# A change to a kernel

A Trainium2 kernel in Tile. Each change is traced through the code before it is run; then its result is given, and at the end why.

## The inputs

From the reference program:

~~~python
D_MODEL = 1024
BATCH = 1
SEQ = 256
DEPTH = 2
GRID_W = 64
CTX_LEN = 256
N_EVEN = (DEPTH + 1) // 2
N_ODD = DEPTH // 2
EPS = 1e-6
A_CH = D_MODEL // 2
CONV_K = 31
B_CH = D_MODEL // 2
B_HEADS = 8
B_HD = B_CH // B_HEADS
CHUNK = 128
IN_E = 2 * A_CH + 2 * B_CH
QK_NOPE = 128
QK_ROPE = 64
V_HD = 128
MLA_HEADS = D_MODEL // V_HD
Q_RANK = 384
KV_RANK = 256
IN_O = Q_RANK + KV_RANK + QK_ROPE
ROPE_AXIS = QK_ROPE // 2
ROPE_FREQS = ROPE_AXIS // 2
ROPE_BASE = 10000.0
Q_BLOCK = 128
ATTN_SCALE = (QK_NOPE + QK_ROPE) ** -0.5
D_FF = 2816
N_EXPERTS = 8
TOP_K = 2
D_EXPERT = 3584
kernel_name = 'hybrid_conv_gmlp_mla_moe_dit'
_drawn_inputs = setup_inputs
def setup_inputs(seed: int = 0) -> dict:
    key = jax.random.key(seed)
    ks = iter(jax.random.split(key, 64))
    def nrm(shape, s=1.0):
        return jax.random.normal(next(ks), shape, jnp.float32) * s
    def gain(shape):
        return 1.0 + nrm(shape, 0.02)
    D = D_MODEL
    return {
        'x': nrm((BATCH, SEQ, D)),
        'c': nrm((BATCH, D)),
        'ctx': nrm((BATCH, CTX_LEN, D)),
        'c_ctx': nrm((D,)),
        'w_ada': nrm((DEPTH, D, 6 * D), 0.5 * D ** -0.5),
        'b_ada': nrm((DEPTH, 6 * D), 0.02),
        'norm_g': gain((DEPTH, 2, D)),
        'e_w_in': nrm((N_EVEN, D, IN_E), D ** -0.5),
        'e_conv_w': nrm((N_EVEN, CONV_K, A_CH), CONV_K ** -0.5),
        'e_conv_b': nrm((N_EVEN, A_CH), 0.02),
        'e_ln_a_g': gain((N_EVEN, A_CH)),
        'e_ln_a_b': nrm((N_EVEN, A_CH), 0.02),
        'e_ln_v_g': gain((N_EVEN, B_CH)),
        'e_ln_v_b': nrm((N_EVEN, B_CH), 0.02),
        'e_w_s': nrm((N_EVEN, B_HEADS, CHUNK, CHUNK), CHUNK ** -0.5),
        'e_b_s': gain((N_EVEN, B_HEADS, CHUNK)),
        'e_w_out': nrm((N_EVEN, A_CH + B_CH, D), (A_CH + B_CH) ** -0.5),
        'e_ffn_w1': nrm((N_EVEN, D, D_FF), D ** -0.5),
        'e_ffn_w3': nrm((N_EVEN, D, D_FF), D ** -0.5),
        'e_ffn_w2': nrm((N_EVEN, D_FF, D), D_FF ** -0.5),
        'o_w_in': nrm((N_ODD, D, IN_O), D ** -0.5),
        'o_g_q': gain((N_ODD, Q_RANK)),
        'o_g_kv': gain((N_ODD, KV_RANK)),
        'o_w_uq': nrm((N_ODD, Q_RANK, MLA_HEADS * (QK_NOPE + QK_ROPE)), Q_RANK ** -0.5),
        'o_w_ukv': nrm((N_ODD, KV_RANK, MLA_HEADS * (QK_NOPE + V_HD)), KV_RANK ** -0.5),
        'o_w_o': nrm((N_ODD, MLA_HEADS * V_HD, D), (MLA_HEADS * V_HD) ** -0.5),
        'o_router': nrm((N_ODD, D, N_EXPERTS), D ** -0.5),
        'o_exp_w1': nrm((N_ODD, N_EXPERTS, D, D_EXPERT), D ** -0.5),
        'o_exp_w3': nrm((N_ODD, N_EXPERTS, D, D_EXPERT), D ** -0.5),
        'o_exp_w2': nrm((N_ODD, N_EXPERTS, D_EXPERT, D), D_EXPERT ** -0.5),
        'final_g': gain((D,)),
    }
def setup_inputs(seed=0):
    import zlib
    import numpy as np
    out = dict(_drawn_inputs(seed))
    spreads = {}
    factors = {'ctx': 2.992,
     'norm_g': 3.029,
     'e_conv_b': 8.0,
     'e_ln_a_g': 22.596,
     'e_ln_a_b': 25.029,
     'e_ln_v_g': 8.0,
     'e_ln_v_b': 8.0,
     'e_b_s': 8.0,
     'o_g_q': 8.0,
     'o_g_kv': 8.0,
     'final_g': 19.71}
    for name, (base, spread) in spreads.items():
        noise = np.random.default_rng([zlib.crc32(name.encode()), seed]).standard_normal(out[name].shape)
        drawn = base * np.exp(spread * noise) if base else spread * noise
        out[name] = __import__('jax').numpy.asarray(drawn.astype(out[name].dtype))
    for name, factor in factors.items():
        out[name] = (out[name] * factor).astype(out[name].dtype)
    return out
~~~

## The kernel

This version passes the check below. Parts that the changes do not touch are left out, as marked.

~~~python
from contextlib import ExitStack
import numpy as np
import concourse.bacc as bacc
import concourse.bass as bass
import concourse.tile as tile
from concourse import mybir
from concourse.bass_utils import run_bass_kernel_spmd
from concourse._compat import with_exitstack
F32 = mybir.dt.float32
F32R = mybir.dt.float32r
I32 = mybir.dt.int32
AF = mybir.ActivationFunctionType
ALU = mybir.AluOpType
AX = mybir.AxisListType
PSUM = bass.MemoryType.PSUM
P = 128
D = 1024
KD = D // P
TX = 256
T = 512
EPS = 1e-6
CONV_K = 31
PADW = TX + CONV_K - 1
GRID_W = 64
N_FF = 22
FF_CUT = (0, 8, 15, 22)
HEADS = 8
ATTN_SCALE = 192 ** -0.5
N_EXP = 8
D_EXP = 3584
N_J = D_EXP // 512
CAP = P
# ... lines 33 to 39 stand in the diff
_CST = {}
_at = 0
for _n, _w in (("ident", 128), ("tri", 128), ("iota", 128), ("lt", 64), ("cos", 256), ("sin", 256)):
    _CST[_n] = (_at, _w)
    _at += _w
N_CST = _at
class Stream:
    def __init__(self, nc, pool, specs, loads_ahead, splits_ahead):
        self.nc, self.pool = nc, pool
        self.specs = specs
        self.loads_ahead, self.splits_ahead = loads_ahead, splits_ahead
        self.raws = {}
        self.order = []
        for s in specs:
            if s[1] not in self.order:
                self.order.append(s[1])
        self.pos = {k: i for i, k in enumerate(self.order)}
        self.last = {}
# ... lines 58 to 74 stand in the diff
        while self.split < min(n, len(self.specs)):
            name, key, _, off, size, exact = self.specs[self.split]
# ... lines 77 to 100 stand in the diff
        off = 0
        for name, size in parts:
            specs.append((name, key, src, off, size, exact))
            off += size
# ... lines 105 to 147 stand in the diff
            chunk(("e13", e, j, h), w["e13"][e, j, h], [(f"e13_{e}_{j}_{4 * h + k}", 1024) for k in range(4)])
        for e2, j2 in steps[i - 1 : i] if i else ():
            chunk(("e2", e2, j2), w["e2"][e2, j2], [(f"e2_{e2}_{j2}_{f}", 1024) for f in range(4)])
# ... lines 151 to 154 left out
def trunk(ctx: ExitStack, tc, w, out, taps=None):
    nc = tc.nc
    taps = taps or {}
    const = ctx.enter_context(tc.tile_pool(name="const", bufs=1))
    wp = ctx.enter_context(tc.tile_pool(name="wp", bufs=4))
    ps = ctx.enter_context(tc.tile_pool(name="ps", bufs=1, space=PSUM))
    tmp = ctx.enter_context(tc.tile_pool(name="tmp", bufs=5))
    small = ctx.enter_context(tc.tile_pool(name="small", bufs=2))
    n_mm = [0]
    def bank(kind="mm"):
        if kind == "mm":
            i = n_mm[0] % 6
            n_mm[0] += 1
            kind = "A" if i < 4 else "B"
        bufs = {"A": 4, "B": 2, "C": 2}[kind]
        return ps.tile([P, 512], F32, tag=kind, bufs=bufs, name=f"bank{kind}")
    def scratch(dtype=F32):
        return tmp.tile([P, T], dtype, tag="tmp", name="scratch")
    def mm3(acc, wh, wl, ah, al, first, last):
        nc.tensor.matmul(acc, wh, ah, start=first, stop=False)
        nc.tensor.matmul(acc, wh, al, start=False, stop=False)
        nc.tensor.matmul(acc, wl, ah, start=False, stop=last)
    def hilo(hi, lo, src):
        nc.scalar.copy(hi, src)
        nc.vector.tensor_sub(lo, src, hi.bitcast(F32))
# ... lines 180 to 197 stand in the diff
        return cst[:, _CST[n][0] : _CST[n][0] + _CST[n][1]]
    ident = cst_("ident")
    eps = const.tile([P, 1], F32, name="eps")
    nc.vector.memset(eps, EPS)
    ones = const.tile([P, P], F32, name="ones")
# ... lines 203 to 206 left out
    adaT = const.tile([P, 2, 12, 4, 2], F32, name="adaT")
    gsc = const.tile([P, 2, 2, KD, 2], F32, name="gsc")
    ng = prm_("ng").rearrange("p (l s k r) -> p l s k r", l=2, s=2, k=KD)
    bada = prm_("bada").rearrange("p (l c b r) -> p l c b r", l=2, c=12, b=4)
    idle = const.tile([P, 1], F32, name="idle")
    def shift(l, s, k, r):
        return adaT[:, l, 6 * s + k // 2, k % 2, r : r + 1]
    def gain(l, s, k, r):
        return gsc[:, l, s, k, r : r + 1]
    def gated(l, s, k, r):
        return adaT[:, l, 6 * s + 4 + k // 4, k % 4, r : r + 1]
# ... lines 218 to 224 stand in the diff
                for q in range(4):
                    nc.tensor.matmul(acc[32 * q : 32 * q + 32, :], cs[:, 2 * q + i, :], wt[:, 2 * q + i, :],
# ... lines 227 to 272 stand in the diff
        cut = KD - 3
        for k in range(cut):
            for m in range(4):
                wh, wl = parts[m]
                mm3(accs[m][:, :n_tok], wh[:, k * P : (k + 1) * P], wl[:, k * P : (k + 1) * P], hi(k), lo(k), k == 0, False)
        for m in range(4):
            for k in range(cut, KD):
                wh, wl = parts[m]
                mm3(accs[m][:, :n_tok], wh[:, k * P : (k + 1) * P], wl[:, k * P : (k + 1) * P], hi(k), lo(k), False, k == KD - 1)
            yield m, accs[m]
    def one(name, hi, lo, n_tok, nk=KD):
        acc = bank()
        wh, wl = ws.get(name)
        for k in range(nk):
            mm3(acc[:, :n_tok], wh[:, k * P : (k + 1) * P], wl[:, k * P : (k + 1) * P], hi(k), lo(k), k == 0, k == nk - 1)
# ... lines 288 to 301 stand in the diff
            nc.vector.scalar_tensor_tensor(out=xT[:, k, c], in0=acc[:, c], scalar=gated(0, s, k, r),
                                           in1=xT[:, k, c], op0=ALU.mult, op1=ALU.add)
# ... lines 304 to 309 stand in the diff
    def quads():
        return [hq.tile([P, 4, T], F32R, tag="hq", name="hq") for _ in range(4)]
    def operand():
        h = quads()
        return (lambda k: h[k // 4][:, k % 4, :]), (lambda k: h[2 + k // 4][:, k % 4, :])
# ... lines 315 to 330 stand in the diff
        def tap_step(m, j):
            o, i = pair(cv[:, m, :]), pad[:, m, :, j : j + TX]
            if j == 0:
                nc.vector.tensor_scalar(out=o, in0=i, scalar1=cw[:, m, 0:1], scalar2=prm_("cb")[:, m : m + 1],
                                        op0=ALU.mult, op1=ALU.add)
            else:
                nc.vector.scalar_tensor_tensor(out=o, in0=i, scalar=cw[:, m, j : j + 1], in1=o,
                                               op0=ALU.mult, op1=ALU.add)
        def glu(m, val, gate):
# ... lines 340 to 362 stand in the diff
            got[m] = one(f"win1{m}", hi, lo, T)
            if m % 2:
                glu(2 + m // 2, got[m - 1], got[m])
# ... lines 366 to 368 left out
        for q in range(4):
            wh, wl = ws.get(f"winv{q}")
# ... lines 371 to 404 left out
        for m in range(4):
            sacc = bank()
            for t in range(4):
                for hd in (2 * m, 2 * m + 1):
                    o = 64 * (hd % 2)
                    nc.tensor.matmul(sacc[o : o + 64, t * P : (t + 1) * P], vs[t][:, hd * 64 : (hd + 1) * 64],
                                     ws_t[:, hd, :], start=True, stop=True, tile_position=(0, o))
            s = scratch()
            bb = bc[:, 2, m * P : (m + 1) * P].unsqueeze(1).to_broadcast([P, 4, P])
            nc.vector.tensor_add(s.rearrange("p (c i) -> p c i", c=4), sacc.rearrange("p (c i) -> p c i", c=4), bb)
# ... lines 415 to 423 stand in the diff
                m = 2 * (q % 2) + mm
                for k in range(4):
                    c = slice((mm * 4 + k) * P, (mm * 4 + k + 1) * P)
                    mm3(accs[m], wh[:, c], wl[:, c], y[which][:, k, :], y[2 + which][:, k, :],
                        first and k == 0, last and k == 3)
        oacc = [bank() for _ in range(4)]
        for q in range(2):
            wout_part(oacc, 0, q, 0, True, False)
# ... lines 432 to 447 stand in the diff
            a = scratch()
            nc.scalar.activation(a, n, AF.Silu, bias=prm_("lab")[:, m : m + 1], scale=prm_("lag")[:, m : m + 1])
            hilo(y[1][:, m, :], y[3][:, m, :], a)
        st = Sum(T)
        ready_for(AF.Sqrt)
        for g in range(2):
            if g == 1:
                oacc = [bank() for _ in range(4)]
                for q in range(2):
                    wout_part(oacc, 1, q, 0, True, False)
            for q in range(2, 4):
                wout_part(oacc, g, q, 1, False, True)
                for m in (2 * (q % 2), 2 * (q % 2) + 1):
                    residual(4 * g + m, oacc[m], 0)
                    st.square(xT[:, 4 * g + m, :])
# ... lines 463 to 471 stand in the diff
        def act(i, a1, a3):
            s = scratch()
            nc.scalar.activation(s, a1, AF.Silu)
# ... lines 475 to 477 left out
        st = Sum(T)
        for t in range(3):
# ... lines 480 to 494 left out
            for m in range(KD):
                acc = one(f"f2_{t}_{m}", lambda k: gh[:, k, :], lambda k: gl[:, k, :], T, f1 - f0)
# ... lines 497 to 508 stand in the diff
    kpe_h = lp.tile([P, T], F32R, name="kpe_h")
    kpe_l = lp.tile([P, T], F32R, name="kpe_l")
    kvn_h = lp.tile([P, 2, T], F32R, name="kvn_h")
    kvn_l = lp.tile([P, 2, T], F32R, name="kvn_l")
# ... lines 513 to 521 left out
    with tc.tile_pool(name="latent", bufs=1, side="left", reuse_waits="tile") as lt:
        kvl = lt.tile([P, 2, T], F32, name="kvl")
        ql = lt.tile([P, 3, TX], F32, name="ql")
        skv, sq = Sum(T), Sum(TX)
        for m, acc in four_outer([f"owkv{m}" for m in range(4)], hi, lo):
# ... lines 527 to 545 left out
                    nc.vector.scalar_tensor_tensor(out=n, in0=kvl[:, i, :], scalar=prm_("gkv")[:, i : i + 1], in1=rkv,
                                                   op0=ALU.mult, op1=ALU.mult)
# ... lines 548 to 551 left out
            nc.vector.scalar_tensor_tensor(out=n, in0=ql[:, m, :], scalar=prm_("gq")[:, m : m + 1], in1=rq,
                                           op0=ALU.mult, op1=ALU.mult)
            hilo(qn_h[:, m, :], qn_l[:, m, :], n)
    left.close()
    ap = left.enter_context(tc.tile_pool(name="att", bufs=2, side="left", reuse_waits="tile"))
# ... lines 557 to 562 stand in the diff
            for k in range(3):
                c = slice((b * 3 + k) * P, (b * 3 + k + 1) * P)
# ... lines 565 to 568 left out
        wh, wl = ws.get(f"qr{p}")
        acc = bank()
# ... lines 571 to 574 left out
        r = scratch()[:, :TX]
        rope(r, acc[:, :TX], acc[:, TX:])
# ... lines 577 to 593 stand in the diff
    def scores(p, q_h, q_l, r_h, r_l, ks):
        probs = []
        for b in range(2):
            k_h, k_l = ks[b]
# ... lines 598 to 617 left out
        wh, wl = ws.get(f"v{p}")
# ... lines 619 to 652 left out
    st = Sum(TX)
    ready_for(AF.Sqrt)
    for m in range(KD):
        acc = one(f"wo{m}", lambda k: o_h[:, k, :], lambda k: o_l[:, k, :], TX)
# ... lines 657 to 662 left out
    rt = prm_("rt").rearrange("p (k e) -> p k e", k=KD)
    mo = left.enter_context(tc.tile_pool(name="moe", bufs=1, side="left", reuse_waits="tile"))
    tok_h = mo.tile([P, 2, D], F32R, name="tok_h")
    tok_l = mo.tile([P, 2, D], F32R, name="tok_l")
    pos = mo.tile([P, 2, N_EXP], F32, name="pos")
    gate = mo.tile([P, 2, N_EXP], F32, name="gate")
    count = mo.tile([P, 1], I32, name="count")
    iota = cst_("iota")
    rstd = st.rstd(D)
    with tc.tile_pool(name="route", bufs=1, side="right", reuse_waits="tile") as rp:
# ... lines 673 to 694 stand in the diff
        eq = rp.tile([P, 2, N_EXP, N_EXP], F32, name="eq")
        nc.vector.tensor_tensor(out=gt, in0=other, in1=mine, op=ALU.is_gt)
        nc.vector.tensor_tensor(out=eq, in0=other, in1=mine, op=ALU.is_equal)
# ... lines 698 to 704 stand in the diff
        for t in range(2):
            nc.tensor.matmul(pacc[:, t * 8 : t * 8 + 8], cst_("tri"), mask[:, t, :], start=True, stop=(t == 0))
# ... lines 707 to 710 left out
        nc.vector.tensor_scalar(out=off, in0=mask, scalar1=-4096.0, scalar2=4096.0, op0=ALU.mult, op1=ALU.add)
        nc.vector.tensor_add(pos, off, pacc[:, :16].rearrange("p (t e) -> p t e", t=2))
# ... lines 713 to 727 stand in the diff
                                    op0=ALU.add, op1=ALU.is_equal)
        else:
            nc.vector.tensor_scalar(out=dst, in0=iota, scalar1=pos[:, t, e : e + 1], scalar2=None, op0=ALU.is_equal)
    def add_back(kp, acc):
        for k in (2 * kp, 2 * kp + 1):
            nc.vector.scalar_tensor_tensor(out=x1[:, k, :], in0=acc[:, (k % 2) * TX : (k % 2 + 1) * TX],
                                           scalar=gated(1, 1, k, 0), in1=x1[:, k, :], op0=ALU.mult, op1=ALU.add)
    with tc.tile_pool(name="exp", bufs=2, side="right", reuse_waits="tile") as ep:
# ... lines 736 to 744 stand in the diff
                acc = bank("C")
                c = slice(k * P, (k + 1) * P)
# ... lines 747 to 753 left out
        def transpose_hots(ep_):
            tp = bank("C")
            for i in range(2):
                for t in range(2):
# ... lines 758 to 770 stand in the diff
            s = slice((e % 2) * CAP, (e % 2 + 1) * CAP)
            for k in range(KD):
                wh, wl = ws.get(f"e13_{e}_{j}_{k}")
# ... lines 774 to 819 left out
        def scatter(e, y_h, y_l):
            for kp in range(4):
                acc = bank("C")
                for k in (2 * kp, 2 * kp + 1):
                    o = acc[:, (k % 2) * TX : (k % 2 + 1) * TX]
                    c = slice(k * P, (k + 1) * P)
# ... lines 826 to 831 stand in the diff
            g = up(e, j)
            if ready:
                scatter(*ready)
                ready = None
            if i:
# ... lines 837 to 859 stand in the diff
    def bank(tag):
        return ps.tile([P, 512], F32, tag=tag, bufs={"A": 4, "B": 2, "C": 2}[tag], name="over")
    with tc.tile_pool(name="over", bufs=1, side="right") as op:
        for e in range(N_EXP):
            G = op.tile([P, 2, CAP], F32, tag="G", name="G")
            GT = op.tile([P, TX], F32, tag="GT", name="GT")
            tp = bank("C")
# ... lines 867 to 873 left out
            gs = op.tile([P, 1], F32, tag="gs", name="gs")
# ... lines 875 to 887 left out
                    raw = wp.tile([P, 4096], F32, tag="raw", name="raw")
# ... lines 889 to 903 left out
                raw = wp.tile([P, 4096], F32, tag="raw", name="raw")
# ... lines 905 to 929 left out
    cst = np.zeros((P, N_CST), np.float32)
    put = lambda n, v: cst.__setitem__((slice(None), slice(_CST[n][0], _CST[n][0] + _CST[n][1])), v)
# ... lines 932 to 942 left out
def _tiles(wt, cols):
    wt = wt[:, cols] if cols is not None else wt
    k, n = wt.shape[0] // P, wt.shape[1] // P
    return wt.reshape(k, P, n, P).transpose(1, 2, 0, 3).reshape(P, -1)
# ... lines 947 to 949 left out
def layouts(x, c, ctx, c_ctx, w_ada, b_ada, norm_g, e_w_in, e_conv_w, e_conv_b, e_ln_a_g, e_ln_a_b, e_ln_v_g, e_ln_v_b,
# ... lines 951 to 954 left out
    def put(n, v):
        prm[:, _PRM[n][0] : _PRM[n][0] + _PRM[n][1]] = v.reshape(P, -1)
    put("cc", np.stack([_cols(c[0]), _cols(c_ctx)], 2))
    sel = np.zeros((P, 2), np.float32)
# ... lines 959 to 964 left out
    put("bada", np.repeat(_cols(b_ada)[:, :, js], 2, -1))
    put("cw", _cols(e_conv_w[0]).transpose(0, 2, 1))
# ... lines 967 to 973 stand in the diff
    bs = np.repeat(e_b_s[0].reshape(4, 2, 1, P), 64, 2).transpose(1, 2, 0, 3).reshape(P, 512)
    a["bc"] = np.stack([np.broadcast_to(e_ln_v_g[0], (P, 512)), np.broadcast_to(e_ln_v_b[0], (P, 512)), bs], 1)
# ... lines 976 to 998 left out
    prs = []
    for p in range(4):
        h0, h1 = 2 * p, 2 * p + 1
        q = o_w_uq[0]
        n0, n1 = h0 * 192 + np.arange(128), h1 * 192 + np.arange(128)
        r0, r1 = h0 * 192 + 128, h1 * 192 + 128
        rp = np.concatenate([r0 + np.arange(64), r1 + np.arange(64), r0 + sw, r1 + sw])
# ... lines 1006 to 1013 stand in the diff
    a["e13"] = w13.transpose(0, 5, 2, 4, 3, 1, 6).reshape(N_EXP, N_J, 2, P, 4096)
    a["e2"] = o_exp_w2[0].reshape(N_EXP, N_J, 4, P, D).transpose(0, 1, 3, 2, 4).reshape(N_EXP, N_J, P, 4096)
    return {k: np.ascontiguousarray(v) for k, v in a.items()}
def kernel(**inputs):
    arrays = layouts(**{k: np.asarray(v) for k, v in inputs.items()})
    nc = bacc.Bacc("TRN2", target_bir_lowering=False, num_devices=1, dynamic_dma_scratch_size=1024)
    w = {k: nc.dram_tensor(k, v.shape, mybir.dt.from_np(v.dtype), kind="ExternalInput").ap() for k, v in arrays.items()}
    out = nc.dram_tensor("out", (P, KD, TX), F32, kind="ExternalOutput").ap()
    with tile.TileContext(nc) as tc:
        trunk(tc, w, out)
    r = run_bass_kernel_spmd(nc, [arrays], core_ids=[0])
    got = r.results[0]["out"]
    return np.ascontiguousarray(got.transpose(2, 1, 0)).reshape(1, TX, D)
~~~

## The check

Each version is built for the chip and then run in the instruction-level simulator with its race detector on. The run must end, and the outputs must be finite and agree with the reference within bounds. A version can fail by a data race, a semaphore race, a deadlock, NaN or inf, wrong values, a read of memory that it has not written, or a refusal by the build. The simulator fills memory that was never written with NaN and refuses most reads of bytes that still belong to an earlier tile. Tile gives a tile its slot at its first write; tiles of one tag take their slots in the order in which the code first writes them, while other ready work may be reordered; a deadlock over slots is found when the kernel is built.

## Change 1, to the kernel above

~~~diff
--- before.py
+++ after.py
@@ -33,7 +33,7 @@
 _PRM = {}
 _at = 0
 for _n, _w in (("cc", 16), ("sel", 2), ("ng", 64), ("bada", 192), ("cw", 4 * CONV_K), ("cb", 4), ("lag", 4), ("lab", 4),
-               ("gq", 3), ("gkv", 2), ("fg", 8), ("rt", 64)):
+               ("gq", 3), ("gkv", 2), ("fg", 8), ("rt", 256), ("sel8", 8)):
     _PRM[_n] = (_at, _w)
     _at += _w
 N_PRM = _at
@@ -58,17 +58,20 @@
         for i, s in enumerate(specs):
             self.last[s[1]] = i
         self.src = {s[1]: s[2] for s in specs}
+        self.at = {s[0]: i for i, s in enumerate(specs)}
         self.loaded = 0
         self.split = 0
         self.done = {}
-        self.i = 0
     def load_to(self, n):
         while self.loaded < min(n, len(self.order)):
             key = self.order[self.loaded]
             src = self.src[key]
             w = src.shape[1]
             raw = self.pool.tile([P, 4096], F32, tag="raw", name=f"raw{self.loaded}")
-            self.nc.sync.dma_start(raw[:, :w], src)
+            n = 4 if self.loaded == len(self.order) - 1 else 1
+            for i in range(n):
+                c = slice(i * w // n, (i + 1) * w // n)
+                self.nc.sync.dma_start(raw[:, c], src[:, c])
             self.raws[key] = raw
             self.loaded += 1
     def split_to(self, n):
@@ -77,24 +80,21 @@
             self.load_to(self.pos[key] + 1)
             raw = self.raws[key][:, off : off + size]
             if exact:
-                self.done[self.split] = raw
+                self.done[name] = raw
             else:
                 wh = self.pool.tile([P, 1024], F32R, tag="wh", name=f"wh{self.split}")
                 wl = self.pool.tile([P, 1024], F32R, tag="wl", name=f"wl{self.split}")
                 self.nc.scalar.copy(wh[:, :size], raw)
                 self.nc.vector.tensor_sub(wl[:, :size], raw, wh[:, :size].bitcast(F32))
-                self.done[self.split] = (wh, wl)
+                self.done[name] = (wh, wl)
             if self.last[key] == self.split:
                 del self.raws[key]
             self.split += 1
     def get(self, name):
-        want, key = self.specs[self.i][:2]
-        assert want == name, (want, name)
-        self.load_to(self.pos[key] + 1 + self.loads_ahead)
-        self.split_to(self.i + 1 + self.splits_ahead)
-        got = self.done.pop(self.i)
-        self.i += 1
-        return got
+        i = self.at[name]
+        self.load_to(self.pos[self.specs[i][1]] + 1 + self.loads_ahead)
+        self.split_to(i + 1 + self.splits_ahead)
+        return self.done.pop(name)
 def weight_order(w):
     specs = []
     def chunk(key, src, parts, exact=False):
@@ -105,43 +105,46 @@
     def ada(l, *cs):
         for c in cs:
             chunk(("ada", l, c), w["ada"][l, c], [(f"ada{l}_{c}", 4096)], True)
-    ada(0, 0, 1)
+    ada(0, 0)
     chunk(("win", 0), w["win"][0], [(f"win0{m}", 1024) for m in range(4)])
-    ada(0, 2, 3)
+    ada(0, 1, 2, 3)
     chunk(("win", 1), w["win"][1], [(f"win1{m}", 1024) for m in range(4)])
     ada(0, 4, 5)
     chunk("winv", w["win"][2], [(f"winv{q}", 1024) for q in range(4)])
     ada(0, 6, 7)
     chunk("winu", w["win"][3], [(f"winu{m}", 1024) for m in range(4)])
     ada(0, 8, 9, 10, 11)
-    for g in range(2):
-        chunk(("wout", g), w["wout"][g], [(f"wout{g}{q}", 1024) for q in range(4)])
+    chunk(("wout", 0), w["wout"][0], [(f"wout0{q}", 1024) for q in range(4)])
     ada(1, 0, 1, 2, 3)
+    chunk(("wout", 1), w["wout"][1], [(f"wout1{q}", 1024) for q in range(4)])
     ffn = {}
     for i in range(N_FF // 2):
         n = len(specs)
         chunk(("ffn", i), w["f13"][i], [(f"f{h}_{2 * i + f}", 1024) for f in range(2) for h in (1, 3)])
         ffn[2 * i], ffn[2 * i + 1] = specs[n : n + 2], specs[n + 2 : n + 4]
         del specs[n:]
+    specs += ffn.pop(0) + ffn.pop(1)
+    ada(1, 4, 5, 6)
     for t in range(3):
         for f in range(FF_CUT[t], FF_CUT[t + 1]):
-            specs += ffn[f]
+            specs += ffn.pop(f, [])
         nk = FF_CUT[t + 1] - FF_CUT[t]
         for g in range(2):
             chunk(("f2", t, g), w[f"f2{t}"][g], [(f"f2_{t}_{4 * g + m}", nk * P) for m in range(4)])
-    ada(1, 4, 5, 6, 7, 8, 9)
+        if t < 2:
+            ada(1, 10 + t)
     chunk("owin_kv", w["owkv"], [(f"owkv{m}", 1024) for m in range(4)])
+    ada(1, 7, 8, 9)
     chunk("owin_q", w["owq"], [(f"owq{m}", 1024) for m in range(3)])
     late = []
     for p in range(4):
-        chunk(("pair", p), w["opair"][p], [(f"qn{p}", 768), (f"qr{p}", 768), (f"k{p}", 512), (f"v{p}", 512)])
+        chunk(("pair", p), w["opair"][p], [(f"k{p}", 512), (f"qn{p}", 768), (f"qr{p}", 768), (f"v{p}", 512)])
         late.append(specs.pop())
         if p:
             specs.append(late[p - 1])
     specs.append(late[3])
     for g in range(2):
         chunk(("wo", g), w["wo"][g], [(f"wo{4 * g + m}", 1024) for m in range(4)])
-    ada(1, 10, 11)
     steps = [(e, j) for e in range(N_EXP) for j in range(N_J)]
     for i, (e, j) in enumerate(steps):
         for h in range(2):
@@ -180,18 +183,20 @@
     def tap(name, ap):
         if name in taps:
             nc.sync.dma_start(taps[name], ap)
+    ctx.enter_context(tc.manual_schedule(engines={mybir.EngineType.DVE}))
     prm = const.tile([P, N_PRM], F32, name="prm")
     nc.sync.dma_start(prm, w["prm"])
     right = ExitStack()
     xp = right.enter_context(tc.tile_pool(name="xp", bufs=1, side="right"))
     xT = xp.tile([P, KD, T], F32, name="xT")
+    cst = const.tile([P, N_CST], F32, name="cst")
+    nc.sync.dma_start(cst[:, :P], w["cst"][:, :P])
+    ws = Stream(nc, wp, weight_order(w), 3, 1)
+    ws.load_to(1)
     for i in range(2):
         nc.sync.dma_start(xT[:, 4 * i : 4 * i + 4, :], w["x"][:, 4 * i : 4 * i + 4, :])
-    ws = Stream(nc, wp, weight_order(w), 3, 1)
-    ws.load_to(3)
-    cst = const.tile([P, N_CST], F32, name="cst")
-    nc.sync.dma_start(cst, w["cst"])
     ws.load_to(4)
+    nc.sync.dma_start(cst[:, P:], w["cst"][:, P:])
     def prm_(n):
         return prm[:, _PRM[n][0] : _PRM[n][0] + _PRM[n][1]]
     def cst_(n):
@@ -218,7 +223,7 @@
     def ready_for(func):
         nc.scalar.activation(idle, eps, func)
     def ada(l, *chunks):
-        for c in chunks:
+        def sums(c):
             wt = ws.get(f"ada{l}_{c}").rearrange("p (k n) -> p k n", k=KD)
             acc = bank("C")
             for i in range(2):
@@ -227,46 +232,65 @@
                                      start=(i == 0), stop=(i == 1), tile_position=(0, 32 * q))
             rows = scratch()
             nc.scalar.copy(rows, acc)
-            tp = bank("C")
+            return c, acc, rows
+        def finish(c, acc, rows):
             for b in range(4):
-                nc.tensor.matmul(tp[:, 2 * b : 2 * b + 2], rows[:, b * P : (b + 1) * P], prm_("sel"), start=True, stop=True)
-            nc.vector.tensor_add(adaT[:, l, c], tp[:, :8].rearrange("p (b r) -> p b r", b=4), bada[:, l, c])
+                nc.tensor.matmul(acc[:, 2 * b : 2 * b + 2], rows[:, b * P : (b + 1) * P], prm_("sel"), start=True, stop=True)
+            nc.vector.tensor_add(adaT[:, l, c], acc[:, :8].rearrange("p (b r) -> p b r", b=4), bada[:, l, c])
             s, c6 = c // 6, c % 6
             if c6 < 4:
                 k = slice(2 * c6, 2 * c6 + 2)
                 nc.vector.scalar_tensor_tensor(out=gsc[:, l, s, k, :], in0=adaT[:, l, c, 2:4, :], scalar=1.0,
                                                in1=ng[:, l, s, k, :], op0=ALU.add, op1=ALU.mult)
+        last = None
+        for c in chunks:
+            now = sums(c)
+            if last:
+                finish(*last)
+            last = now
+        finish(*last)
     def run(steps):
         for s in steps:
             s()
     class Sum:
         def __init__(self, n):
-            self.n, self.acc = n, small.tile([P, T], F32, tag="sum", name="sum", bufs=2)[:, :n]
-            self.held, self.begun = None, False
+            self.n, self.acc, self.begun = n, None, False
         def square(self, ap):
             if not self.begun:
+                self.acc = self.acc if self.acc is not None else small.tile([P, T], F32, tag="sum", name="sum", bufs=2)[:, : self.n]
                 nc.scalar.activation(self.acc, ap, AF.Square)
             else:
                 sq = scratch()[:, : self.n]
                 nc.scalar.activation(sq, ap, AF.Square)
                 nc.vector.tensor_add(self.acc, self.acc, sq)
             self.begun = True
-        def add(self, ap):
-            if self.held is None:
-                self.held = ap
-            else:
-                nc.vector.tensor_add(self.acc, self.acc if self.begun else self.held, ap)
-                self.begun = True
-        def total(self):
-            t = bank("C")[:, : self.n]
-            nc.tensor.matmul(t, ones, self.acc, start=True, stop=True)
-            return t
+        def square_product(self, ap, first, last):
+            sq = scratch()[:, : self.n]
+            nc.scalar.activation(sq, ap, AF.Square)
+            if first:
+                self.sums = bank("C")
+            self.columns(sq, first, last)
+        def columns(self, ap, first, last):
+            n = self.n // P
+            for i in range(n):
+                nc.tensor.matmul(self.sums[:, i : i + 1], ap[:, i * P : (i + 1) * P], ones[:, 0:1],
+                                 start=first and i == 0, stop=last and i == n - 1)
         def rstd(self, count):
-            t = self.total()
-            r = small.tile([P, T], F32, tag="rstd", name="rstd", bufs=1)[:, : self.n]
-            nc.scalar.activation(r, t, AF.Sqrt, bias=eps, scale=1.0 / count)
-            nc.vector.reciprocal(r, r)
-            return r
+            nt = self.n // P
+            if self.begun:
+                self.sums = bank("C")
+                self.columns(self.acc, True, True)
+            t = self.sums
+            r = small.tile([P, 4], F32, tag="root", name="root")
+            nc.scalar.activation(r[:, :nt], t[:, :nt], AF.Sqrt, bias=eps, scale=1.0 / count)
+            nc.vector.reciprocal(r[:, :nt], r[:, :nt])
+            out = bank()[:, : self.n]
+            for i in range(nt):
+                c = slice(i * P, (i + 1) * P)
+                d = small.tile([P, P], F32, tag="diag", name="diag", bufs=4)
+                nc.vector.tensor_scalar_mul(d, ident, r[:, i : i + 1])
+                nc.tensor.matmul(out[:, c], ones, d, start=True, stop=True)
+            return out
     def four_outer(names, hi, lo, n_tok=T):
         accs = [bank() for _ in range(4)]
         parts = [ws.get(nm) for nm in names]
@@ -288,14 +312,16 @@
         return acc
     x1 = const.tile([P, KD, TX], F32, name="x1")
     def modulated(k, rstd, l, s, hi, lo):
-        xn = scratch()
-        nc.vector.tensor_mul(xn, xT[:, k, :], rstd)
-        h = scratch()
+        n = scratch()
         for r in range(2):
             c = slice(r * TX, (r + 1) * TX)
-            nc.scalar.activation(h[:, c], xn[:, c], AF.Identity, bias=shift(l, s, k, r),
-                                 scale=gain(l, s, k, r))
-        hilo(hi, lo, h)
+            nc.vector.scalar_tensor_tensor(out=n[:, c], in0=xT[:, k, c], scalar=gain(l, s, k, r), in1=rstd[:, c],
+                                           op0=ALU.mult, op1=ALU.mult)
+            nc.scalar.activation(hi[:, c], n[:, c], AF.Identity, bias=shift(l, s, k, r))
+        for r in range(2):
+            c = slice(r * TX, (r + 1) * TX)
+            nc.vector.scalar_tensor_tensor(out=lo[:, c], in0=n[:, c], scalar=shift(l, s, k, r), in1=hi[:, c].bitcast(F32),
+                                           op0=ALU.add, op1=ALU.subtract)
     def residual(k, acc, s):
         for r in range(2):
             c = slice(r * TX, (r + 1) * TX)
@@ -304,6 +330,7 @@
     st = Sum(T)
     for k in range(KD):
         st.square(xT[:, k, :])
+    ada(0, 0)
     rstd = st.rstd(D)
     left = ExitStack()
     hq = left.enter_context(tc.tile_pool(name="hq", bufs=4, side="left", reuse_waits="tile"))
@@ -315,16 +342,19 @@
     hi, lo = operand()
     with tc.tile_pool(name="mix", bufs=1, side="right", reuse_waits="tile") as mix:
         ws_t = mix.tile([P, 8, P], F32, name="ws_t")
-        nc.scalar.dma_start(ws_t, w["ws"])
         bc = mix.tile([P, 3, 512], F32, name="bc")
-        nc.scalar.dma_start(bc, w["bc"])
         pad = mix.tile([P, 4, 2, PADW], F32, name="pad")
+        tap_h = mix.tile([P, CONV_K], F32R, name="tap_h")
+        tap_l = mix.tile([P, CONV_K], F32R, name="tap_l")
         half = CONV_K // 2
         nc.gpsimd.memset(pad[:, :, :, :half], 0.0)
         nc.gpsimd.memset(pad[:, :, :, half + TX :], 0.0)
         cv = mix.tile([P, 4, T], F32, name="cv")
         u = mix.tile([P, 4, T], F32, name="u")
         cw = prm_("cw").rearrange("p (m j) -> p m j", m=4)
+        hilo(tap_h, tap_l, cw[:, 3, :])
+        mean_w = mix.tile([P, P], F32, name="mean_w")
+        nc.gpsimd.memset(mean_w, 1.0 / 512)
         taps_left = []
         def pair(ap):
             return ap.rearrange("p (r t) -> p r t", r=2)
@@ -340,23 +370,46 @@
             sg = scratch()
             nc.scalar.activation(sg, gate, AF.Sigmoid)
             nc.vector.tensor_mul(pad[:, m, :, half : half + TX], pair(val), pair(sg))
-            taps_left.extend([lambda j=j: tap_step(m, j) for j in range(CONV_K)])
+            if m < 3:
+                taps_left.extend([lambda j=j: tap_step(m, j) for j in range(CONV_K)])
+        def conv_products():
+            acc = bank()
+            pad_h = mix.tile([P, 2, PADW], F32R, tag="v", name="pad_h", bufs=4)
+            pad_l = mix.tile([P, 2, PADW], F32R, tag="v", name="pad_l", bufs=4)
+            hilo(pad_h, pad_l, pad[:, 3])
+            for j in range(CONV_K):
+                if j % 2 == 0:
+                    d = mix.tile([P, 2, 2, P], F32R, tag="v", name="d", bufs=4)
+                for i, tp in enumerate((tap_h, tap_l)):
+                    nc.scalar.activation(d[:, j % 2, i, :], ident, AF.Copy, scale=tp[:, j : j + 1].bitcast(F32))
+                mm3(pair(acc), d[:, j % 2, 0, :], d[:, j % 2, 1, :], pad_h[:, :, j : j + TX], pad_l[:, :, j : j + TX],
+                    j == 0, j == CONV_K - 1)
+                if j % 4 == 3:
+                    fill(4)
+            nc.scalar.activation(cv[:, 3, :], acc, AF.Identity, bias=prm_("cb")[:, 3:4])
         def fill(n):
             run(taps_left[:n])
             del taps_left[:n]
         got = {}
-        ada(0, 0, 1)
         accs = [bank() for _ in range(4)]
         parts = [ws.get(f"win0{m}") for m in range(4)]
-        for c in range(4):
-            for k in (2 * c, 2 * c + 1):
+        nc.sync.dma_start(ws_t, w["ws"])
+        nc.sync.dma_start(bc, w["bc"])
+        def first(m, k):
+            wh, wl = parts[m]
+            mm3(accs[m], wh[:, k * P : (k + 1) * P], wl[:, k * P : (k + 1) * P], hi(k), lo(k), k == 0, k == KD - 1)
+        for k in range(KD):
+            if k % 2 == 0:
+                if k:
+                    ada(0, k // 2)
                 modulated(k, rstd, 0, 0, hi(k), lo(k))
-            for m in range(4):
-                wh, wl = parts[m]
-                for k in (2 * c, 2 * c + 1):
-                    mm3(accs[m], wh[:, k * P : (k + 1) * P], wl[:, k * P : (k + 1) * P], hi(k), lo(k), k == 0, k == KD - 1)
-            if c < 2:
-                ada(0, c + 2)
+                modulated(k + 1, rstd, 0, 0, hi(k + 1), lo(k + 1))
+            if 0 < k < 6:
+                for m in range(4):
+                    first(m, k - 1)
+        for m in (0, 2, 1, 3):
+            for k in range(5, KD):
+                first(m, k)
         for m in range(2):
             glu(m, accs[m], accs[2 + m])
         for m in range(4):
@@ -415,9 +468,9 @@
             nc.gpsimd.tensor_mul(u[:, m, :], u[:, m, :], s)
             hilo(y[0][:, m, :], y[2][:, m, :], u[:, m, :])
             fill(2)
-        for c in range(8, 12):
-            ada(0, c)
-            fill(5)
+        ada(0, 8, 9, 10, 11)
+        fill(8)
+        conv_products()
         def wout_part(accs, g, q, which, first, last):
             wh, wl = ws.get(f"wout{g}{q}")
             for mm in range(2):
@@ -432,16 +485,15 @@
             fill(10)
         fill(len(taps_left))
         ready_for(AF.Sqrt)
-        su = Sum(T)
-        for m in range(4):
-            su.add(cv[:, m, :])
-        mean = small.tile([P, T], F32, tag="rstd", name="mean", bufs=1)
-        nc.scalar.activation(mean, su.total(), AF.Copy, scale=1.0 / 512)
-        su = Sum(T)
+        mean = bank("C")
+        for i, m in enumerate((0, 1, 3, 2)):
+            nc.tensor.matmul(mean, mean_w, cv[:, m, :], start=(i == 0), stop=(i == 3))
+        var = Sum(T)
         for m in range(4):
             nc.vector.tensor_sub(cv[:, m, :], cv[:, m, :], mean)
-            su.square(cv[:, m, :])
-        ra = su.rstd(512)
+            var.square_product(cv[:, m, :], m == 0, m == 3)
+        ra = var.rstd(512)
+        ada(1, 0, 1, 2, 3)
         for m in range(4):
             n = scratch()
             nc.vector.tensor_mul(n, cv[:, m, :], ra)
@@ -463,9 +515,9 @@
     tap("mix", xT)
     rstd = st.rstd(D)
     hi, lo = operand()
+    ada(1, 4, 5, 6)
     for k in range(KD):
         modulated(k, rstd, 0, 1, hi(k), lo(k))
-    ada(1, 0, 1, 2, 3)
     with tc.tile_pool(name="ffn", bufs=1, side="right", reuse_waits="tile") as fp:
         gh = fp.tile([P, 8, T], F32R, name="gh")
         gl = fp.tile([P, 8, T], F32R, name="gl")
@@ -497,12 +549,15 @@
                 residual(m, acc, 1)
                 if t == 2:
                     st.square(xT[:, m, :])
+            if t < 2:
+                ada(1, 10 + t)
     tap("l0", xT)
     rstd = st.rstd(D)
     hi, lo = operand()
     for k in range(KD):
         modulated(k, rstd, 1, 0, hi(k), lo(k))
-    ada(1, 4, 5, 6, 7, 8, 9)
+        if k == 1:
+            ada(1, 7, 8, 9)
     nc.gpsimd.tensor_copy(x1, xT[:, :, :TX])
     right.close()
     lp = right.enter_context(tc.tile_pool(name="lp", bufs=1, side="right", reuse_waits="tile"))
@@ -557,6 +612,17 @@
     o_h = ap.tile([P, HEADS, TX], F32R, name="o_h", bufs=1)
     o_l = ap.tile([P, HEADS, TX], F32R, name="o_l", bufs=1)
     def project(p):
+        wh, wl = ws.get(f"k{p}")
+        ks = []
+        for b in range(2):
+            acc = bank()
+            for k in range(2):
+                c = slice((b * 2 + k) * P, (b * 2 + k + 1) * P)
+                mm3(acc, wh[:, c], wl[:, c], kvn_h[:, k, :], kvn_l[:, k, :], k == 0, k == 1)
+            k_h = ap.tile([P, T], F32R, tag="k_h", name="k_h", bufs=3)
+            k_l = ap.tile([P, T], F32R, tag="k_l", name="k_l", bufs=3)
+            hilo(k_h, k_l, acc)
+            ks.append((k_h, k_l))
         wh, wl = ws.get(f"qn{p}")
         acc = bank()
         for b in range(2):
@@ -577,17 +643,6 @@
         r_h = ap.tile([P, TX], F32R, tag="r_h", name="r_h")
         r_l = ap.tile([P, TX], F32R, tag="r_l", name="r_l")
         hilo(r_h, r_l, r)
-        wh, wl = ws.get(f"k{p}")
-        ks = []
-        for b in range(2):
-            acc = bank()
-            for k in range(2):
-                c = slice((b * 2 + k) * P, (b * 2 + k + 1) * P)
-                mm3(acc, wh[:, c], wl[:, c], kvn_h[:, k, :], kvn_l[:, k, :], k == 0, k == 1)
-            k_h = ap.tile([P, T], F32R, tag="k_h", name="k_h", bufs=3)
-            k_l = ap.tile([P, T], F32R, tag="k_l", name="k_l", bufs=3)
-            hilo(k_h, k_l, acc)
-            ks.append((k_h, k_l))
         return q_h, q_l, r_h, r_l, ks
     def pairs(t):
         return t.rearrange("p b n -> p (b n)")
@@ -673,22 +728,20 @@
         h = rp.tile([P, KD, TX], F32, name="h")
         for k in range(KD):
             xn = scratch()[:, :TX]
-            nc.vector.tensor_mul(xn, x1[:, k, :], rstd)
-            nc.scalar.activation(h[:, k, :], xn, AF.Identity, bias=shift(1, 1, k, 0), scale=gain(1, 1, k, 0))
-        ada(1, 10, 11)
+            nc.vector.scalar_tensor_tensor(out=xn, in0=x1[:, k, :], scalar=gain(1, 1, k, 0), in1=rstd,
+                                           op0=ALU.mult, op1=ALU.mult)
+            nc.scalar.activation(h[:, k, :], xn, AF.Identity, bias=shift(1, 1, k, 0))
         lacc = bank("C")
+        for k in range(KD):
+            q = k % 4
+            nc.tensor.matmul(lacc[32 * q : 32 * q + 32, :TX], rt[:, k, :], h[:, k, :], start=(k < 4), stop=(k >= 4),
+                             tile_position=(0, 32 * q))
+        rows = rp.tile([P, TX], F32, name="rows")
+        nc.vector.tensor_copy(rows, lacc[:, :TX])
         for t in range(2):
-            for k in range(KD):
-                nc.tensor.matmul(lacc[:, t * 8 : t * 8 + 8], h[:, k, t * P : (t + 1) * P], rt[:, k, :],
-                                 start=(k == 0), stop=(k == KD - 1))
-        lg = rp.tile([P, 2, N_EXP], F32, name="lg")
+            nc.tensor.matmul(lacc[:, t * 8 : t * 8 + 8], rows[:, t * P : (t + 1) * P], prm_("sel8"), start=True, stop=True)
+        lg = mo.tile([P, 2, N_EXP], F32, name="lg")
         nc.vector.tensor_copy(lg.rearrange("p t e -> p (t e)"), lacc[:, :16])
-        for t in range(2):
-            for q in range(2):
-                tp = bank()
-                for k in range(4):
-                    nc.tensor.transpose(tp[:, k * P : (k + 1) * P], h[:, 4 * q + k, t * P : (t + 1) * P], ident)
-                hilo(tok_h[:, t, q * 512 : (q + 1) * 512], tok_l[:, t, q * 512 : (q + 1) * 512], tp)
         mine = lg.unsqueeze(3).to_broadcast([P, 2, N_EXP, N_EXP])
         other = lg.unsqueeze(2).to_broadcast([P, 2, N_EXP, N_EXP])
         gt = rp.tile([P, 2, N_EXP, N_EXP], F32, name="gt")
@@ -698,7 +751,7 @@
         earlier = cst_("lt").rearrange("p (a b) -> p a b", a=N_EXP).unsqueeze(1).to_broadcast([P, 2, N_EXP, N_EXP])
         nc.vector.tensor_mul(eq, eq, earlier)
         nc.vector.tensor_add(gt, gt, eq)
-        mask = rp.tile([P, 2, N_EXP], F32, name="mask")
+        mask = mo.tile([P, 2, N_EXP], F32, name="mask")
         nc.vector.tensor_reduce(out=mask, in_=gt, axis=AX.X, op=ALU.add)
         nc.vector.tensor_scalar(out=mask, in0=mask, scalar1=1.5, scalar2=None, op0=ALU.is_lt)
         pacc = bank("C")
@@ -713,15 +766,12 @@
         most = rp.tile([P, 1], F32, name="most")
         nc.vector.reduce_max(out=most, in_=pacc[:, 16:24], axis=AX.X)
         nc.vector.tensor_copy(count, most)
-        top = rp.tile([P, 2, 3], F32, name="top")
-        nc.vector.tensor_reduce(out=top[:, :, 0], in_=lg, axis=AX.X, op=ALU.max)
-        ex = rp.tile([P, 2, N_EXP], F32, name="ex")
-        nc.vector.tensor_tensor(out=ex, in0=lg, in1=top[:, :, 0:1].to_broadcast([P, 2, N_EXP]), op=ALU.subtract)
-        nc.scalar.activation(ex, ex, AF.Exp)
-        nc.vector.tensor_mul(ex, ex, mask)
-        nc.vector.tensor_reduce(out=top[:, :, 1], in_=ex, axis=AX.X, op=ALU.add)
-        nc.vector.reciprocal(top[:, :, 2], top[:, :, 1])
-        nc.vector.tensor_tensor(out=gate, in0=ex, in1=top[:, :, 2:3].to_broadcast([P, 2, N_EXP]), op=ALU.mult)
+        for q in range(2):
+            for t in range(2):
+                tp = bank()
+                for k in range(4):
+                    nc.tensor.transpose(tp[:, k * P : (k + 1) * P], h[:, 4 * q + k, t * P : (t + 1) * P], ident)
+                hilo(tok_h[:, t, q * 512 : (q + 1) * 512], tok_l[:, t, q * 512 : (q + 1) * 512], tp)
     def one_hot(dst, e, t, shift):
         if shift:
             nc.vector.tensor_scalar(out=dst, in0=iota, scalar1=float(shift), scalar2=pos[:, t, e : e + 1],
@@ -736,9 +786,10 @@
         G = ep.tile([P, 2, N_EXP, CAP], F32R, name="G", bufs=1)
         GT = ep.tile([P, N_EXP, TX], F32R, name="GT", bufs=1)
         gs = ep.tile([P, N_EXP], F32, name="gs", bufs=1)
-        for e in range(N_EXP):
-            for t in range(2):
-                one_hot(G[:, t, e, :], e, t, 0)
+        def hots(p):
+            for e in (2 * p, 2 * p + 1):
+                for t in range(2):
+                    one_hot(G[:, t, e, :], e, t, 0)
         def gather(p):
             xe = ep.tile([P, KD, 2, 2 * CAP], F32R, tag="xe", name="xe")
             for k in range(KD):
@@ -758,13 +809,24 @@
                     nc.tensor.transpose(tp[:, i * TX + t * P : i * TX + (t + 1) * P],
                                         G[:, t, 2 * ep_ + i, :].bitcast(F32), ident)
             nc.scalar.copy(GT[:, 2 * ep_ : 2 * ep_ + 2, :].rearrange("p e n -> p (e n)"), tp)
+        hots(0)
         xes = {0: gather(0)}
-        gacc = bank("C")
-        for e in range(N_EXP):
-            for t in range(2):
-                nc.tensor.matmul(gacc[:, e : e + 1], G[:, t, e, :].bitcast(F32), gate[:, t, e : e + 1],
-                                 start=(t == 0), stop=(t == 1))
-        nc.vector.tensor_copy(gs, gacc[:, :N_EXP])
+        def gates():
+            top = mo.tile([P, 2, 3], F32, name="top")
+            nc.vector.tensor_reduce(out=top[:, :, 0], in_=lg, axis=AX.X, op=ALU.max)
+            ex = mo.tile([P, 2, N_EXP], F32, name="ex")
+            nc.vector.tensor_tensor(out=ex, in0=lg, in1=top[:, :, 0:1].to_broadcast([P, 2, N_EXP]), op=ALU.subtract)
+            nc.scalar.activation(ex, ex, AF.Exp)
+            nc.vector.tensor_mul(ex, ex, mask)
+            nc.vector.tensor_reduce(out=top[:, :, 1], in_=ex, axis=AX.X, op=ALU.add)
+            nc.vector.reciprocal(top[:, :, 2], top[:, :, 1])
+            nc.vector.tensor_tensor(out=gate, in0=ex, in1=top[:, :, 2:3].to_broadcast([P, 2, N_EXP]), op=ALU.mult)
+            gacc = bank("C")
+            for e in range(N_EXP):
+                for t in range(2):
+                    nc.tensor.matmul(gacc[:, e : e + 1], G[:, t, e, :].bitcast(F32), gate[:, t, e : e + 1],
+                                     start=(t == 0), stop=(t == 1))
+            nc.vector.tensor_copy(gs, gacc[:, :N_EXP])
         def up(e, j):
             xe = xes[e // 2]
             a1, a3 = ps.tile([P, 512], F32, tag="A", bufs=4, name="a1"), ps.tile([P, 512], F32, tag="A", bufs=4, name="a3")
@@ -826,6 +888,10 @@
                     nc.tensor.matmul(o, y_h[:, c], GT[:, e, :], start=True, stop=False)
                     nc.tensor.matmul(o, y_l[:, c], GT[:, e, :], start=False, stop=True)
                 add_back(kp, acc)
+                if e == N_EXP - 1:
+                    for k in (2 * kp, 2 * kp + 1):
+                        st.square(x1[:, k, :])
+        st = Sum(TX)
         steps = [(e, j) for e in range(N_EXP) for j in range(N_J)]
         turned, ready = None, None
         for i, (e, j) in enumerate(steps):
@@ -837,23 +903,29 @@
                 ready = down(*steps[i - 1], *turned)
             turned = turn(g)
             if i < 4:
+                if i:
+                    hots(i)
                 transpose_hots(i)
+            if i == 4:
+                gates()
             if e % 2 and j == 2 and e + 1 < N_EXP:
                 xes[e // 2 + 1] = gather(e // 2 + 1)
         ready = down(*steps[-1], *turned)
+        ready_for(AF.Sqrt)
         scatter(*ready)
     tap("moe", x1)
     most = nc.values_load(count[0:1, 0:1], min_val=0, max_val=TX)
     with tc.If(most > CAP):
         overflow(tc, w, wp, ps, scratch, one_hot, add_back, tok_h, tok_l, gate, ident)
-    st = Sum(TX)
-    for k in range(KD):
-        st.square(x1[:, k, :])
+        st.begun = False
+        for k in range(KD):
+            st.square(x1[:, k, :])
     rstd = st.rstd(D)
     for k in range(KD):
         nc.vector.scalar_tensor_tensor(out=x1[:, k, :], in0=x1[:, k, :], scalar=prm_("fg")[:, k : k + 1], in1=rstd,
                                        op0=ALU.mult, op1=ALU.mult)
-    nc.sync.dma_start(out, x1)
+        if k % 2:
+            nc.sync.dma_start(out[:, k - 1 : k + 1, :], x1[:, k - 1 : k + 1, :])
     left.close()
 def overflow(tc, w, wp, ps, scratch, one_hot, add_back, tok_h, tok_l, gate, ident):
     nc = tc.nc
@@ -967,7 +1039,10 @@
     for n, v in (("cb", e_conv_b[0]), ("lag", e_ln_a_g[0]), ("lab", e_ln_a_b[0]), ("gq", o_g_q[0]), ("gkv", o_g_kv[0]),
                  ("fg", final_g)):
         put(n, _cols(v))
-    put("rt", o_router[0].reshape(KD, P, N_EXP).transpose(1, 0, 2))
+    rt = np.zeros((P, KD, 32), np.float32)
+    rt[:, :, :N_EXP] = o_router[0].reshape(KD, P, N_EXP).transpose(1, 0, 2)
+    put("rt", rt)
+    put("sel8", np.arange(P)[:, None] % 32 == np.arange(N_EXP)[None, :])
     a["prm"] = prm
     a["cst"] = _tables()
     a["x"] = np.concatenate([x[0], ctx[0]]).reshape(T, KD, P).transpose(2, 1, 0)
@@ -1006,8 +1081,8 @@
         kv = o_w_ukv[0]
         k0, k1 = h0 * 256 + np.arange(128), h1 * 256 + np.arange(128)
         vv = kv[:, np.concatenate([k0 + 128, k1 + 128])].reshape(2, P, 256).transpose(1, 0, 2).reshape(P, -1)
-        prs.append(np.concatenate([_tiles(q, np.concatenate([n0, n1])), _tiles(q, rp),
-                                   _tiles(kv, np.concatenate([k0, k1])), vv], 1))
+        prs.append(np.concatenate([_tiles(kv, np.concatenate([k0, k1])), _tiles(q, np.concatenate([n0, n1])),
+                                   _tiles(q, rp), vv], 1))
     a["opair"] = np.stack(prs)
     a["wo"] = np.stack([_tiles(o_w_o[0][:, g * 512 : (g + 1) * 512], None) for g in range(2)])
     w13 = np.stack([o_exp_w1[0], o_exp_w3[0]], 1).reshape(N_EXP, 2, 2, 4, P, N_J, 512)
~~~

### Trace

Step 1, the hunks in order.
- `_PRM`: `rt` grows 64 to 256, `sel8` is new.
- `Stream`: `get` and `done` go by name; the last chunk loads in four DMAs, and `n` is reused inside `load_to`.
- `weight_order`: the `ada` chunks and the pair parts move.
- Prologue: `tc.manual_schedule(engines={mybir.EngineType.DVE})`; `cst` arrives in two DMAs.
- `ada`: `finish` reuses the bank of `sums`. `Sum`: column sums, a diagonal broadcast, result in PSUM.
- `modulated`: DVE, ACT, DVE; `lo` is written by DVE.
- Mix: channel group 3 of the convolution on TensorE, tag "v" reused, a new first-projection loop, mean by matmul.
- FFN, layer 1, `project`: `ada` calls and the k part move.
- Router and experts: tiled logits, `hots`, `gates`, late squares, split store.
- `layouts`: `rt` padded, `sel8`, pair columns permuted.

Step 2, `load_to`. The loop tests `self.loaded < min(n, len(self.order))`, and the body sets `n` to 1. Does a key go missing? `load_to(1)` loads key 0. `load_to(4)` loads key 1, then stops, since 2 < 1 is false. `get("ada0_0")` calls `load_to(4)` and loads key 2; `win00` loads key 3, `win01` key 4. Each call with a deficit loads one, and `split_to` asks for one more when needed. The jump at `ada1_4` passes the key `("ffn", 0)`: the four gets of `wout1` have already loaded ffn 0, ada1_4 and ada1_5; three gets then bring ada1_6, ffn 1 and one beyond. The jump at `ada1_7` follows many `f2` gets and fares alike. The last key gets `n = 4` and all four quarters. The shadowed name only delays loads; no `KeyError` follows.

Step 3, `Sum`. `columns` puts `start=first and i == 0` on one matmul; columns 1 to 3 have no start. The Trainium skill's PSUM page states that a starting matmul clears the written bits over the whole bank in its quadrants, and that a later one overwrites where the bit is clear. Columns 1 to 3 therefore overwrite at m = 0 and add for m = 1 to 3. `rstd` returns a bank; its readers, as in `in1=rstd[:, c]`, take the other tensor from SBUF, so there is one PSUM input. The uses inside the omitted latent lines cannot be checked.

Step 4, `ada` banks. `sums(c+1)` takes the second "C" slot while `last` holds the first; `finish(c)` overwrites columns 0:8 after `nc.scalar.copy(rows, acc)` has read them, an ordering Tile tracks. With three chunks the third takes the slot that `finish` of the first lets go. Two slots are enough.

Step 5, router. Stationary `rt[:, k, :]` is 128 by 32, and the output takes partitions 32q to 32q+31. k = 0..3 start the four quadrants, k = 4..7 add. `sel8` sums rows with p % 32 == e; padded rows meet zero weights. `rows` is copied before `lacc` is rewritten. Values agree.

Step 6, convolution and experts. "v" has four slots: `pad_h`, `pad_l`, then `d` twice, rotating; the `vs` readers stand earlier. Group 3 adds its bias in the closing activation. `hots(i)` for i = 1..3 precedes `transpose_hots(i)`, and `gather(1)` comes at e=1, j=2. `gates()` runs at i=4; the reader of `gs` is not printed.

Step 7, DVE order. The new context names DVE, and its name says that the order there is the one written. Can an instruction written early on DVE wait for something that needs a later DVE instruction? `wp` has `bufs=4`, and the "wh" and "wl" tiles pass no `bufs`, so each tag has four slots. Specs by index: 0 ada0_0; 1 to 4 win00..win03; 5, 6, 7 ada0_1..3; 8 win10.

After `parts = [ws.get(f"win0{m}") ...]` all four "wl" slots are full; the look-ahead of win03 is ada0_1, which is exact and takes no slot. Trips of `for k in range(KD)`:
- k = 0: `modulated(0)`, `modulated(1)`.
- k = 2: `ada(0, 1)`; `split_to(7)` ends at ada0_2. Exact.
- k = 4: `ada(0, 2)`; `split_to(8)` ends at ada0_3. Exact.
- k = 6: `ada(0, 3)`; i = 7, `split_to(7 + 1 + 1)` = 9 splits index 8, win10.

That split writes a fifth `wl` by `self.nc.vector.tensor_sub(wl[:, :size], raw, ...)`. Its slot is that of win00.

Step 8, who frees that slot. The last readers of win00's `wl` are `first(0, 5)`, `first(0, 6)`, `first(0, 7)`, written after the loop. `first(0, 6)` reads `hi(6)` and `lo(6)`. Those come from `modulated(6)`, called after `ada(0, 3)`: DVE writes `n`, ACT writes `hi`, DVE writes `lo`. All of these DVE writes stand behind the `tensor_sub` of win10. The cycle is:
- DVE `tensor_sub` of win10 waits for win00's slot;
- the slot waits for TensorE `first(0, 6)` and `first(0, 7)`;
- those wait for DVE `lo(6)` and `lo(7)`;
- these wait, in the fixed DVE order, behind the `tensor_sub`.

Would reordering rescue it? Before the change DVE was under the scheduler, so the stalled `tensor_sub` could be passed by `modulated`. With the order pinned, it cannot.

Step 9, the same shape elsewhere. `ada(1, 4, 5, 6)` before the FFN's `modulated` calls splits f1_0, f3_0, f1_1, f3_1, and its last get splits f1_2, a fifth tile; the slot of f1_0 is read by matmuls needing all eight `lo(k)`. `ada(1, 7, 8, 9)` at k == 1 splits owkv0..3 and then owq0, before `modulated(2)` to `modulated(7)`. Both close the same loop, so with DVE pinned and four slots per tag the look-ahead at these gets is not workable.

Step 10, weighing. The numeric rewrites in steps 3 to 6 hold as far as printed. The slot cycle is on every schedule that keeps DVE as written, and is met first at win10, when the kernel is built. The remaining doubt is whether `manual_schedule` keeps strict written order; no printed line says. The forecast is a deadlock over the "wl" slots.

Verdict before the run: it deadlocks (chance of passing: 27 in 100).

### Result

The version deadlocked.

~~~text
DeadlockException: Deadlock detected!
Tile wh8_352 (needed by I-354, InstTensorCopy from kernel.py::87) is waiting for a slot of tag 'wh' of pool 'wp' (bufs=4); all of that tag's slots are held by wh1_123, wh2_194, wh3_200, wh4_204.
Tile bankC_592 (needed by I-593, InstMatmult from kernel.py::231) is waiting for a slot of tag 'C' of pool 'ps' (bufs=2); all of that tag's slots are held by bankC_356, bankC_575.
Tile raw10_586 (needed by I-587, InstDMACopy from kernel.py::74) is waiting for a slot of tag 'raw' of pool 'wp' (bufs=4); all of that tag's slots are held by raw5_236, raw7_350, raw8_430, raw9_573.
If the tiles on a line above must be live at the same time, raise bufs= for their tag or give some of them another tag.
  line 1097, in kernel: with tile.TileContext(nc) as tc:
~~~

## Trying a fix

Steps 7 to 9 found this fault. wh8_352 is win10's `wh`, split ahead by `get("ada0_3")`; wh1_123 to wh4_204 are win00 to win03. bankC_356, ada0_3's bank, and raw5_236, the win1 chunk, stand behind that pinned split. Exact gets need no look-ahead.

~~~diff
--- before.py
+++ after.py
@@ -94,5 +94,5 @@
         i = self.at[name]
         self.load_to(self.pos[self.specs[i][1]] + 1 + self.loads_ahead)
-        self.split_to(i + 1 + self.splits_ahead)
+        self.split_to(i + 1 + (0 if self.specs[i][5] else self.splits_ahead))
         return self.done.pop(name)
 def weight_order(w):
~~~

`ada0_3`, `ada1_6` and `ada1_9` no longer split `win10`, `f1_2` and `owq0`, so four split tiles stay live until `modulated` has written its operands. The loads still follow the gets, so no key goes missing. Pinned DVE order over PSUM banks or scratch tiles in left-out lines, the latent part above all, and the conditional overflow block could hide a second fault. Chance of passing: 66 in 100.

The patched version passed the check.

The run confirms that splits ahead from exact gets closed the cycle. It does not prove the `ada1_6` and `ada1_9` loops on their own, and the patched version was not run on a chip. The patch cures the fault for the check and keeps DVE pinned. It gives up the look-ahead at other exact gets too, such as `ada0_5` before winv0.

## Why change 1 failed

The rule: under a pinned engine order, a first write that the pinned engine makes or waits for must not need a slot whose readers wait for work written later on that engine. It follows from Tile giving a slot at the first write, and from `tc.manual_schedule(engines={mybir.EngineType.DVE})`, read as keeping DVE in written order.

Before the change DVE was under the scheduler, and that alone protected these lines. `get("ada0_3")` in trip c = 1 already split win10 while win00 to win03 still had readers for k = 4 to 7, but the `modulated` work for those k could pass the stalled split.

On a chip. The build stops while the instructions are being ordered, so no program exists and nothing reaches a chip.

The trace in hindsight. Steps 7 and 8 decided it: index 8, `split_to(7 + 1 + 1)` and the readers of win00 recount correctly.

Step 10 is off in "a deadlock over the "wl" slots": the message names tag `wh`, wanted by a copy. The `tensor_sub` of win10 also reads the tile which that copy fills; the fifth `wl` of step 7 exists but is not what is reported.

Two steps credit the wrong gets, without changing their conclusions. In step 2, ffn 0 is loaded by `get("ada1_2")` and ada1_4 by `get("ada1_3")`; only ada1_5 is loaded by a get of wout1. In step 9, f1_0 is already split by `get("wout13")`, and owkv0 by `get("f2_2_7")`; the `ada` calls split the other three of each group and then the fifth tile.

That `manual_schedule` keeps written order, which step 10 left in doubt, is supported by the result. Step 9's two further loops were not reached by the failing run, and the patched version removes their look-aheads too, so no run tested them alone. The patched version passed with DVE still pinned, which agrees with the numeric readings of steps 3 to 6; steps 3 and 6 leave parts on left-out lines.

To carry over. When a change pins one engine to written order, check every look-ahead that allocates from a rotating tag: if that engine makes the tile's first write or waits for it, the write must not need a slot whose readers wait for work written later on that engine.
